# A change to a kernel

A Trainium2 kernel in raw Bass. Each change is traced through the code before it is run; then its result is given, and at the end why.

## The inputs

From the reference program:

~~~python
D_MODEL = 1024
BATCH = 1
SEQ = 256
DEPTH = 2
CTX_LEN = 256
GRID_W = 64
N_MIXERS = 2
N_HEADS = 8
HEAD_DIM = 64
V_DIM = 2 * HEAD_DIM
QK_WIDTH = N_HEADS * 2 * HEAD_DIM
V_WIDTH = N_HEADS * V_DIM
ROPE_THETA = 10000.0
ROPE_PAIRS = HEAD_DIM // 4
N_FOURIER_GROUPS = 4
FOURIER_GROUP = D_MODEL // N_FOURIER_GROUPS
D_FF = 2816
N_MOD = 9
Q_BLOCK = 128
EPS = 1e-6
N_ATTN_LAYERS = (DEPTH + N_MIXERS - 1) // N_MIXERS
N_FOURIER_LAYERS = DEPTH // N_MIXERS
DEPTH_2 = 1
CHUNK = 64
SB_BLOCK = 128
SB_HEADS = 8
SB_HEAD_DIM = 64
SB_WIDTH = SB_HEADS * SB_HEAD_DIM
RET_HEADS = 8
RET_QK_DIM = 64
RET_V_DIM = 128
RET_QK_WIDTH = RET_HEADS * RET_QK_DIM
RET_V_WIDTH = RET_HEADS * RET_V_DIM
IN_COLS = 3 * SB_WIDTH + 2 * RET_QK_WIDTH + 2 * RET_V_WIDTH
N_BRANCHES = 2
ROPE_BASE = 10000.0
N_GROUPS = 4
EXPERTS_PER_GROUP = 4
N_EXPERTS = N_GROUPS * EXPERTS_PER_GROUP
TOP_K_IN_GROUP = 2
D_FF_EXPERT = 512
_drawn_inputs = setup_inputs
def setup_inputs(seed=0):
    out = dict(first_inputs(seed))
    for name, value in second_inputs(seed + 1).items():
        if name != "x":
            out[name + "_2"] = value
    return out
def setup_inputs(seed=0):
    import zlib
    import numpy as np
    out = dict(_drawn_inputs(seed))
    spreads = {}
    factors = {'attn_q_g': 3.68,
     'attn_k_g': 4.026,
     'attn_lam_q1': 3.816,
     'attn_lam_k1': 5.071,
     'attn_lam_q2': 3.929,
     'attn_lam_k2': 8.0,
     'norm_mix_g_2': 2.679,
     'b_gate_2': 6.304,
     'ret_norm_g_2': 5.062,
     'norm_ffn_g_2': 3.184,
     'b_group_router_2': 4.149,
     'b_expert_router_2': 4.061,
     'norm_final_g_2': 2.841}
    for name, (base, spread) in spreads.items():
        noise = np.random.default_rng([zlib.crc32(name.encode()), seed]).standard_normal(out[name].shape)
        drawn = base * np.exp(spread * noise) if base else spread * noise
        out[name] = __import__('jax').numpy.asarray(drawn.astype(out[name].dtype))
    for name, factor in factors.items():
        out[name] = (out[name] * factor).astype(out[name].dtype)
    return out
~~~

## The kernel

This version passes the check below. Parts that the changes do not touch are left out, as marked.

~~~python
from contextlib import ExitStack
import numpy as np
import concourse.bass as bass
from concourse import mybir
F32 = mybir.dt.float32
F32R = mybir.dt.float32r
ALU = mybir.AluOpType
ACT = mybir.ActivationFunctionType
AX_X = mybir.AxisListType.X
P = 128
D = 1024
KD = D // P
SEQ = 256
CTX = 256
BOTH = SEQ + CTX
X_COLS = slice(CTX, BOTH)
# ... lines 17 to 19 left out
U = 4
HEADS = 8
LAM_INIT = 0.2
THIRDS = (8, 8, 6)
FFN_ROUNDS = sum(2 * t // U for t in THIRDS) + len(THIRDS) * KD // U
MOD_W = 256
MOD_UNITS = N_MOD * D // MOD_W
MOD_NEED = 2 * D // MOD_W
# ... lines 28 to 33 stand in the diff
BIG = 1e30
DEC_W = SEQ + P
# ... lines 36 to 55 left out
        at, n = CONST[name]
# ... lines 57 to 68 left out
    before = (i[:, None] < i[None, :]).astype(np.float32)
    put("keep", np.concatenate([before, np.ones((P, P)), before], 1))
    put("first", np.tile(np.array([4.0, 3.0, 2.0, 1.0]), (P, 1)))
# ... lines 72 to 100 left out
    for name, rounds, nk in stream():
# ... lines 102 to 104 left out
def stream():
    def ffn(name):
        for t, size in enumerate(THIRDS):
            yield f"{name}.up{t}", 2 * size // U, KD
            yield f"{name}.down{t}", KD // U, size
# ... lines 110 to 130 left out
def build(nc, t, out):
# ... lines 132 to 136 left out
    with ExitStack() as ctx:
        place = [((nc.sbuf_base + 63) // 64) * 64]
        def sb(name, width, dt=F32, parts=P, at=None):
            where = place[0] if at is None else at
            if at is None:
                place[0] += 32 * -(-width // 8)
                assert place[0] <= 229344 - 32, (name, place[0])
            return nc.alloc_sbuf_tensor_at(name, [parts, width], dt, offset=where)
        def sem(name):
            return ctx.enter_context(nc.semaphore(name))
# ... lines 147 to 153 left out
        nhi = sb("nhi", KD * BOTH, F32R)
        nlo = sb("nlo", KD * BOTH, F32R)
        cst = sb("cst", N_CONST)
        cols = sb("cols", N_COLS)
        csil = sb("csil", 16)
        modc = sb("modc", 3 * 72)
        acol = sb("acol", 3 * 24)
        gcol = sb("gcol", 3 * 24)
        zcol = sb("zcol", KD)
# ... lines 163 to 168 stand in the diff
        nt = sb("nt", 2 * BOTH)
        sg = sb("sg", 2 * BOTH)
        hf = sb("hf", 2 * BOTH)
        region = place[0]
        hhi = sb("hhi", KD * BOTH, F32R)
        hlo = sb("hlo", KD * BOTH, F32R)
        modw_at = place[0]
        modw = sb("modw", 2 * KD * MOD_W)
        macc = sb("macc", U * MOD_W)
# ... lines 178 to 242 left out
        def bank(b, n=512, first=0, parts=slice(0, P)):
            return ps[parts, 512 * b + first:512 * b + first + n]
        modps = bank(7).rearrange("p (b c) -> p b c", c=2)
        landed = [sem(f"landed{u}") for u in range(U)]
        hi_ready = sem("hi_ready")
        lo_ready = sem("lo_ready")
        slab_done = sem("slab_done")
        evacuated = sem("evacuated")
        sg_ready = sem("sg_ready")
        hhi_ready = sem("hhi_ready")
        hlo_ready = sem("hlo_ready")
        mod_landed = [sem(f"mod_landed{s}") for s in range(2)]
        mod_early_landed = [sem(f"mod_early_landed{m}") for m in range(MOD_FIRST)]
# ... lines 256 to 266 stand in the diff
        nhi_ready = sem("nhi_ready")
        nlo_ready = sem("nlo_ready")
        in_x = sem("in_x")
        in_vec = sem("in_vec")
        in_const = sem("in_const")
        vec_turned = sem("vec_turned")
        cols_ready = sem("cols_ready")
        csil_ready = sem("csil_ready")
        eps_ready = sem("eps_ready")
        dve_link = sem("dve_link")
        act_link = sem("act_link")
        out_done = sem("out_done")
        x_rows_turned = sem("x_rows_turned")
        x_turned = sem("x_turned")
        fin_turned = sem("fin_turned")
        fin_copied = sem("fin_copied")
# ... lines 283 to 301 left out
        def const(name, cols_=None):
            at, n = CONST[name]
            return cst[:, at:at + (n if cols_ is None else cols_)]
# ... lines 305 to 307 left out
        def chunk(x, c, width=BOTH, part=slice(0, BOTH)):
            w = (part.stop if part.stop is not None else width) - (part.start or 0)
            return x[:, bass.ds(c * width + (part.start or 0), w)]
        def tok(T):
            return slice(BOTH - T, BOTH)
        def k128(w):
            return w.rearrange("(k p) n -> p k n", p=P)
        def run(eng, rounds, body, peel_first=False):
            first = 0
            if peel_first and rounds > 1:
                body(0, False)
                first = 1
# ... lines 320 to 346 left out
        def _(sp):
            def mod_unit(l, m, dst, landed_):
                sp.dma_start(dst.rearrange("p (k n) -> p k n", k=KD), k128(t["w_mod"][l])[:, :, bass.ds(m * MOD_W, MOD_W)]).then_inc(landed_, 16)
            for i, src in enumerate((t["ctx"], t["x"])):
                for h in range(2):
                    sp.dma_start(xraw[:, (2 * i + h) * D:(2 * i + h + 1) * D], src[0, h * P:(h + 1) * P, :]).then_inc(in_x, 16)
            for m in range(MOD_NEED):
                mod_unit(0, m, mod_early[m][:, :], mod_early_landed[m])
            def slab(r, u, nk, src, first=False):
                if not first:
                    sp.wait_ge(lo_ready, U * (r - 1) + u + 1)
                sp.dma_start(raw[:, u * SLOT:u * SLOT + nk * P].rearrange("p (k n) -> p k n", k=nk), src).then_inc(landed[u], 16)
            def mod_load(q):
                if isinstance(q, int) and q < 0:
                    return
                if isinstance(q, int) and q < MOD_BOTH:
# ... lines 363 to 373 stand in the diff
                    mod_unit(q_layer[0], m, modw[:, s * KD * MOD_W:(s + 1) * KD * MOD_W], mod_landed[s])
            q_layer = [0]
# ... lines 376 to 381 left out
            def ffn(name, w_gu, w_d, mods=False):
                at = 0
                for th, size in enumerate(THIRDS):
                    r0, rounds, _ = ph[f"{name}.up{th}"]
                    cuts = MOD_CUTS[th] if mods else (0, rounds)
                    for i0, i1 in zip(cuts, cuts[1:]):
                        def up(i):
                            for u in range(U):
                                slab(i + r0, u, KD, cols_of(w_gu, 2 * i + (at + u // 2 + (D_FF // P if u % 2 else 0))),
                                     first=r0 + i1 == 1)
                                if mods and u % 2:
                                    mods_beside(i + r0, u // 2, r0 + i0)
                        if i1 - i0 > 1:
                            with sp.Fori(i0, i1) as i:
                                up(i)
                        else:
                            up(i0)
                        if mods and r0 + i0 == 0:
                            for m in range(MOD_NEED, MOD_FIRST):
                                if m == MOD_NEED + 2:
                                    sp.wait_ge(x_rows_turned, 8)
                                mod_unit(0, m, mod_early[m][:, :], mod_early_landed[m])
                    r0, rounds, _ = ph[f"{name}.down{th}"]
                    for i in range(rounds):
                        for u in range(U):
                            c = U * i + u
                            slab(r0 + i, u, size, k128(w_d[at * P:(at + size) * P, :])[:, :, c * P:(c + 1) * P])
                            if mods and u % 2:
                                mods_beside(r0 + i, u // 2, r0 + i)
                    at += size
            ffn("l0f1", t["ffn1_w_gu"][0], t["ffn1_w_d"][0], mods=True)
            def plain(name, w, c0, nk=KD, mods=False):
                r0, rounds, _ = ph[name]
                for i in range(rounds):
                    for u in range(U):
                        c = c0 + U * i + u
                        slab(r0 + i, u, nk, k128(w)[:, :, c * P:(c + 1) * P])
                        if mods and u % 2 and 2 * (2 * (r0 + i) + u // 2 - 3) < MOD_JOBS:
                            mods_beside(r0 + i, u // 2, r0 + i)
# ... lines 421 to 448 left out
            sp.dma_start(wr[:, :].rearrange("p (k n) -> p k n", k=KD)[:, :, 0:4], k128(t["w_group_router_2"][0])).then_inc(S["in_router"], 16)
            sp.dma_start(wr[:, :].rearrange("p (k n) -> p k n", k=KD)[:, :, 4:20], k128(t["w_expert_router_2"][0])).then_inc(S["in_router"], 16)
            sp.dma_start(rbias[:, 0:4], t["b_group_router_2"][0:1, :].to_broadcast([P, 4])).then_inc(S["in_rbias"], 16)
            sp.dma_start(rbias[:, 4:20], t["b_expert_router_2"][0:1, :].to_broadcast([P, 16])).then_inc(S["in_rbias"], 16)
            sp.dma_start(sel[:, :], t["expert_rows"]).then_inc(S["in_sel"], 16)
# ... lines 454 to 465 left out
            sp.wait_ge(fin_copied, KD)
            for h in range(2):
                sp.dma_start(out[0, h * P:(h + 1) * P, :], yt_out[:, h * D:(h + 1) * D]).then_inc(out_done, 16)
            sp.wait_ge(out_done, 32)
        @block.scalar
        def _(act):
# ... lines 472 to 476 left out
            def split_hi(r, u, nk, wait_done=True):
                act.wait_ge(landed[u], 16 * r + 16)
# ... lines 479 to 485 stand in the diff
                        if squares and i == 0 and u == 0:
                            nc.scalar.activation(rootc[:, :], epsc[:, :], ACT.Sqrt)
# ... lines 488 to 502 stand in the diff
                split0()
# ... lines 504 to 525 stand in the diff
                nc.scalar.activation(rstd[:, 0:T], rv_[:, 0:T], ACT.Sqrt).then_inc(rstd_ready, 1)
            def norm_hi(s, T, shift, full=None, between=None):
# ... lines 528 to 538 left out
            def norm(s, T, shift, full=None):
# ... lines 540 to 558 left out
            nc.scalar.activation(csil[:, :], cols[:, 0:16], ACT.Silu).then_inc(csil_ready, 1)
# ... lines 560 to 564 left out
            def mod_row_copy(m):
# ... lines 566 to 568 left out
                nc.scalar.activation(mrow[:, (m % 2) * MOD_W:(m % 2 + 1) * MOD_W], bank(5 + m % 2, MOD_W, parts=slice(0, 2)), ACT.Copy).then_inc(mod_rows_copied, 1)
            for m in range(MOD_NEED):
# ... lines 571 to 574 left out
                    act.wait_ge(mod_first_done, 4)
                if m >= 5:
# ... lines 577 to 583 stand in the diff
            plain("v")
            act.wait_ge(S["lam_sum"], 1)
            nc.scalar.activation(lams[:, 2:4], lams[:, 0:2], ACT.Exp).then_inc(S["lam_exp"], 1)
            act.wait_ge(evacuated, U * ph["wo"][0])
            for h in range(HEADS):
                if h:
                    act.wait_ge(S["qk_ss"], h)
                nc.scalar.activation(sq[:, 0:QKW], qk[:, h * QKW:(h + 1) * QKW], ACT.Square).then_inc(S["qk_sq"], 1)
                act.wait_ge(S["qk_var"], 2 * h + 2)
                nc.scalar.activation(tq[:, :], tr[:, :], ACT.Sqrt).then_inc(S["qk_rstd"], 1)
            for h in range(HEADS):
                for ti in range(4):
# ... lines 596 to 598 left out
                    nc.scalar.activation(ee[:, ti * BOTH:(ti + 1) * BOTH], bank(4 + ti), ACT.Exp, bias=mx[:, ti:ti + 1],
                                         scale=0.125, accum_out=rsum[:, ti:ti + 1]).then_inc(S["exp_done"], 1)
# ... lines 601 to 603 left out
                for b in range(2):
                    nc.scalar.activation(aT[:, 512 * b:512 * b + 512], bank(b), ACT.Copy).then_inc(S["at_copied"], 1)
# ... lines 606 to 610 left out
            nc.scalar.activation(x_half(nhi), oT[:, :].rearrange("p (k n) -> p k n", k=KD), ACT.Copy).then_inc(S["on_hi"], 1)
# ... lines 612 to 664 left out
            for b in range(N_EXPERTS // 2):
                act.wait_ge(S["cmb_ps"], 2 * b + 2)
                nc.scalar.activation(cmb[:, 512 * b:512 * b + 512], bank(4 + b % 4), ACT.Copy).then_inc(S["cmb_done"], 1)
            r0 = ph["moe"][0]
            def expert(e, last):
                for i in range(2):
                    n_k = KD if i == 0 else 4
# ... lines 672 to 683 left out
        def _(dve):
# ... lines 685 to 689 left out
            v = nc.vector
            def split_lo(r, u, nk):
# ... lines 692 to 698 stand in the diff
                        if mods:
# ... lines 700 to 711 stand in the diff
                    run(dve, rounds, body)
            def rows_pairs(name, evac, side=None):
                r0, rounds, nk = ph[name]
                for i in range(rounds):
                    for p in range(2):
                        dve.wait_ge(slab_done, U * (r0 + i) + 2 * p + 2)
                        evac(p, 2 * i + p)
                        for u in (2 * p, 2 * p + 1):
                            split_lo(i + (r0 + 1), u, nk if i < rounds - 1 else next_nk(name))
# ... lines 721 to 747 stand in the diff
                if not (isinstance(h, int) and h < 2):
                    dve.wait_ge(hlo_ready, h - 1)
                if weigh is not None:
                    dve.wait_ge(slab_done, U * r + 2 * p + 2)
                    v.tensor_tensor(f, up, weigh, ALU.mult).then_inc(S["cu_ready"], 1)
                    up = f
                    dve.wait_ge(S["cu_ready"], h + 1 - moe_h0)
                dve.wait_ge(sg_ready, h + 1)
                v.tensor_tensor(f, sg[:, p * BOTH:p * BOTH + T], up, ALU.mult).then_inc(evacuated, 2)
                split0()
                dve.wait_ge(hhi_ready, h + 1)
                v.tensor_tensor(chunk(hlo, j, part=tok(T)), f, chunk(hhi, j, part=tok(T)).bitcast(F32), ALU.subtract).then_inc(hlo_ready, 1)
# ... lines 760 to 766 stand in the diff
                    def up(i, last):
                        n_k = next_nk(key) if last else nk
                        for p in range(2):
                            def split(u):
                                split_lo(i + (r0 + 1), u, n_k)
                                if mods:
                                    mod_job(i + r0, u, i if isinstance(i, int) and r0 == 0 else max(r0, 1))
# ... lines 774 to 780 stand in the diff
                    for i, (col_, at) in enumerate(zip(g, (T - SEQ, 0))):
                        x = chunk(xs, c, part=slice(BOTH - T + at, BOTH - T + at + SEQ))
                        ins = v.scalar_tensor_tensor(out=x, in0=bank(u, SEQ, at), scalar=col_, in1=x, op0=ALU.mult, op1=ALU.add)
                    ins.then_inc(evacuated, 1)
                return evac
# ... lines 786 to 792 stand in the diff
            def norm_apply(s, T, gain, shift):
                dve.wait_ge(rstd_ready, s + 1)
                def lo_of(k):
                    dve.wait_ge(nhi_ready, KD * s + k + 1)
                    for b, at in zip(shift(k), (T - SEQ, 0)):
                        part = slice(BOTH - T + at, BOTH - T + at + SEQ)
# ... lines 799 to 801 left out
                    ins.then_inc(nlo_ready, 1)
                for k in range(KD):
                    if k >= 2:
                        dve.wait_ge(nlo_ready, KD * s + k - 1)
# ... lines 806 to 844 left out
            for i in range(8):
                dve.wait_ge(x_rows_turned, i + 1)
# ... lines 847 to 852 stand in the diff
            dve.wait_ge(mod_first_done, MOD_NEED)
# ... lines 854 to 858 left out
            dve.wait_ge(mod_first_done, MOD_FIRST)
# ... lines 860 to 866 stand in the diff
            dve.wait_ge(mod_copied, 3)
# ... lines 868 to 879 left out
            def norm(s, T, gain, shift):
                norm_var(s, T)
                norm_apply(s, T, gain, shift)
            def keep(dst_of, width):
                def evac(u, c):
# ... lines 885 to 927 left out
            for h in range(HEADS):
# ... lines 929 to 931 left out
                for q in range(2):
# ... lines 933 to 935 left out
                    v.scalar_tensor_tensor(out=e0, in0=e1, scalar=rsum2[:, 2 * q + 1:2 * q + 2], in1=e0, op0=ALU.mult, op1=ALU.add).then_inc(S["a_done"], 1)
# ... lines 937 to 941 left out
            v.tensor_scalar(qk[:, 0:2048], ps[:, 4 * 512:8 * 512], 1.0 / P, EPS, ALU.mult, ALU.add).then_inc(S["on_var"], 1)
# ... lines 943 to 945 left out
            dve.wait_ge(S["on_rstd"], 1)
# ... lines 947 to 964 stand in the diff
            def rows_of(x, width):
                def evac(p, c):
# ... lines 967 to 969 left out
            def gate_in(u, c):
                v.tensor_scalar(gates[:, bass.ds(c * SEQ, SEQ)], bank(u, SEQ), cols[:, bass.ds(c + VEC["b_gate"], 1)], None, ALU.add).then_inc(evacuated, 1)
# ... lines 972 to 980 left out
            for c in range(4):
# ... lines 982 to 992 left out
                v.tensor_tensor(chunk(nlo, c, part=slice(0, SEQ)), bank(2 * (c % 2), SEQ), chunk(nhi, c, part=slice(0, SEQ)).bitcast(F32), ALU.subtract).then_inc(S["w_done"], 1)
# ... lines 994 to 1014 left out
            v.tensor_scalar(rvar[:, :], ps[:, 4 * 512:8 * 512], 1.0 / P, EPS, ALU.mult, ALU.add).then_inc(S["ro_var"], 1)
# ... lines 1016 to 1019 left out
            for h in range(HEADS):
# ... lines 1021 to 1024 left out
                v.tensor_tensor(chunk(nlo, h, part=X_COLS), y, chunk(nhi, h, part=X_COLS).bitcast(F32), ALU.subtract).then_inc(S["ro_lo"], 1)
            def gated(first):
                def evac(u, c):
# ... lines 1028 to 1033 left out
            dve.wait_ge(evacuated, U * ph["wout"][0])
            for c in range(KD):
                g = gates[:, c * SEQ:(c + 1) * SEQ]
# ... lines 1037 to 1043 stand in the diff
                def best(x, out_, n):
                    link(v.reduce_max(n, x, AX_X))
                    link(v.tensor_scalar(tn(h, "eq", 4), x, n, None, ALU.is_ge))
                    link(v.tensor_tensor(tn(h, "eq", 4), tn(h, "eq", 4), const("first"), ALU.mult))
# ... lines 1048 to 1080 left out
            evac = add_to_x(SEQ, lambda c: [1.0])
            def expert(e, last):
                for i in range(2):
                    n_k = KD if i == 0 else 4
                    for p in range(2):
                        hidden_pair(4 * e + (r0 + i), p, SEQ, 4 * e + (moe_h0 + 2 * i + p), 2 * i + p,
                                    lambda: split_lo(4 * e + (r0 + i + 1), 2 * p, n_k),
                                    lambda: split_lo(4 * e + (r0 + i + 1), 2 * p + 1, n_k), weigh=cmb[:, bass.ds(e * SEQ, SEQ)])
                for i in range(2):
# ... lines 1090 to 1095 stand in the diff
            norm_var(8, SEQ)
            dve.wait_ge(rstd_ready, 9)
# ... lines 1098 to 1107 left out
        def _(pe):
            def w_hi(u, k):
                return hi[:, u * SLOT + k * P:u * SLOT + (k + 1) * P]
            def w_lo(u, k):
                return lo[:, u * SLOT + k * P:u * SLOT + (k + 1) * P]
            def ready(r, u, first=False):
# ... lines 1114 to 1129 stand in the diff
                    return x[:, 2 * p * SLOT:2 * (p + 1) * SLOT].rearrange("p (u n) -> p u n", u=2)[:, :, k * P:(k + 1) * P]
                for i in range(rounds):
                    for p in range(2):
                        ready(r0 + i, 2 * p + 1)
                        for b in range(T // P):
                            part = slice(BOTH - T + b * P, BOTH - T + (b + 1) * P)
                            o = bank(2 * p + b // 2, 2 * P, 2 * P * (b % 2)).rearrange("p (u n) -> p u n", u=2)
                            for k in range(KD):
                                h_, l_ = chunk(nhi, k, part=part), chunk(nlo, k, part=part)
# ... lines 1139 to 1141 left out
                        ins.then_inc(slab_done, 2)
# ... lines 1143 to 1149 left out
                    body(i0)
            def plain(name, T=SEQ, xh=nhi, xl=nlo, part=None, squares=None, chunk_ready=None, side=None):
# ... lines 1152 to 1172 stand in the diff
                    ins = pe.matmul(bank(5 + m % 2, MOD_W, parts=slice(0, 2)), csil[:, :].rearrange("p (c k) -> p k c", c=2)[:, k, :],
                                    mod_early[m][:, k * MOD_W:(k + 1) * MOD_W], start=(k == 0), stop=(k == KD - 1))
# ... lines 1175 to 1183 left out
            def mod_sum(r, u, lowest):
                n = U * lowest + u - MOD_LAG
                if n < 0 or n >= MOD_JOBS:
                    return
# ... lines 1188 to 1195 stand in the diff
                    at = 4 * U * r + 4 * (u - MOD_LAG + MOD_FIRST - MOD_BOTH)
                for b in range(2):
                    w = macc[:, a * MOD_W + b * P:a * MOD_W + (b + 1) * P]
                    ins = pe.matmul(ps[:, bass.ds(at + (7 * 512 + 2 * b), 1)], w, const("ones", 1), start=True, stop=True)
                ins.then_inc(mod_summed, 1)
            h_at = [0]
            def ffn(name, T, norm, mods=False, squares=None):
                for th, size in enumerate(THIRDS):
# ... lines 1204 to 1211 stand in the diff
                        up(0, 0, True)
                        rounds_of(1, rounds, lambda i: up(i, 1))
                    elif mods and th == 1:
                        for i in range(rounds):
                            up(i, i)
                    else:
                        rounds_of(0, rounds, up)
                    r0, rounds, nk = ph[f"{name}.down{th}"]
# ... lines 1220 to 1239 stand in the diff
            pe.wait_ge(in_const, 16)
            pe.transpose(bank(6, N_VEC), vrow[0:N_VEC, 0:P], const("ident")[0:N_VEC, 0:N_VEC])
# ... lines 1242 to 1246 left out
            for i in range(8):
                half, tc = i % 2, i // 2
                if i >= 4:
                    pe.wait_ge(x_turned, i - 3)
                for k in range(4):
# ... lines 1252 to 1259 stand in the diff
                    mod_first_rows(m)
                    mod_first_turn(m - 1)
# ... lines 1262 to 1399 left out
            pe.wait_ge(nlo_ready, KD * 8)
# ... lines 1401 to 1405 left out
            for h in range(2):
                pe.wait_ge(S["rt_comb"], h + 1)
                pe.transpose(bank(2, P, h * P, parts=slice(0, N_EXPERTS)), tn(h, "comb", 16), const("ident")).then_inc(S["rt_turned"], 1)
# ... lines 1409 to 1414 left out
            r0 = ph["moe"][0]
            def expert(e, last):
# ... lines 1417 to 1430 stand in the diff
                    pe.wait_ge(fin_copied, k - 3)
                f = nt[:, (k % 2) * BOTH:(k % 2) * BOTH + SEQ]
# ... lines 1433 to 1458 left out
~~~

## The check

Each version is built for the chip and then run in the instruction-level simulator with its race detector on. The run must end, and the outputs must be finite and agree with the reference within bounds. A version can fail by a data race, a semaphore race, a deadlock, NaN or inf, wrong values, a read of memory that it has not written, or a refusal by the build. The simulator fills memory that was never written with NaN and refuses most reads of bytes that still belong to an earlier tile.

## Change 1, to the kernel above

~~~diff
--- before.py
+++ after.py
@@ -28,6 +28,7 @@
 MOD_FIRST = 3 * D // MOD_W
 MOD_BOTH = 2 * D // MOD_W
 MOD_JOBS = 2 * MOD_UNITS - MOD_FIRST + MOD_BOTH
+MOD_SCALED = 6
 MOD_LAG = 3
 N_EXPERTS = 16
 EXP_FF = 512
@@ -163,6 +164,7 @@
         epsc = sb("epsc", 1)
         rootc = sb("rootc", 1)
         sq = sb("sq", 2 * BOTH)
+        sqsum = sb("sqsum", BOTH)
         rs = sb("rs", BOTH)
         rv_ = sb("rv_", BOTH)
         rstd = sb("rstd", BOTH)
@@ -256,11 +258,14 @@
         mod_first_done = sem("mod_first_done")
         mod_rows = sem("mod_rows")
         mod_rows_copied = sem("mod_rows_copied")
-        mod_chain = sem("mod_chain")
+        mod_scaled = sem("mod_scaled")
+        mod_link = sem("mod_link")
+        mod_jobs = sem("mod_jobs")
         mod_summed = sem("mod_summed")
         mod_copied = sem("mod_copied")
         sq_ready = sem("sq_ready")
         sq_used = sem("sq_used")
+        sq_summed = sem("sq_summed")
         var_ready = sem("var_ready")
         rstd_ready = sem("rstd_ready")
         nt_ready = sem("nt_ready")
@@ -363,11 +368,11 @@
                     if q == 0:
                         sp.wait_ge(mod_first_done, MOD_NEED + 2)
                     elif q >= 2:
-                        sp.wait_ge(mod_chain, 2 * KD * (q - 1))
+                        sp.wait_ge(mod_jobs, 2 * (q - 1))
                     mod_unit(0, MOD_FIRST + q, modw[:, (q % 2) * KD * MOD_W:(q % 2 + 1) * KD * MOD_W], mod_landed[q % 2])
                     return
                 for s in range(2):
-                    sp.wait_ge(mod_chain, 2 * KD * q + KD * (s - 1))
+                    sp.wait_ge(mod_jobs, 2 * q + (s - 1))
                     m = 2 * q + (MOD_FIRST - MOD_BOTH + s)
                     if q_layer[0]:
                         m = 2 * q + (MOD_FIRST - MOD_BOTH + s - MOD_UNITS)
@@ -479,7 +484,7 @@
                 if wait_done:
                     act.wait_ge(slab_done, U * (r - 1) + u + 1)
                 nc.scalar.activation(hi[:, u * SLOT:u * SLOT + nk * P], raw[:, u * SLOT:u * SLOT + nk * P], ACT.Copy).then_inc(hi_ready, 1)
-            def plain(name, side=None, squares=None):
+            def plain(name, side=None, squares=None, mods=False):
                 r0, rounds, nk = ph[name]
                 def body(i, last):
                     for u in range(U):
@@ -488,15 +493,25 @@
                         if squares:
                             square(squares[0], squares[1], U * i + u, U * (r0 + i) + u + 1)
                         n_k = next_nk(name) if last else nk
+                        if mods:
+                            mod_scale(i + r0, u, r0 + i)
                         if n_k:
                             split_hi(i + (r0 + 1), u, n_k)
                         if side:
                             side(U * i + u)
-                if side or squares:
+                if side or squares or mods:
                     for i in range(rounds):
                         body(i, i == rounds - 1)
                 else:
                     run(act, rounds, body)
+            def mod_scale(r, u, lowest):
+                if U * lowest < 2 * MOD_BOTH:
+                    return
+                act.wait_ge(mod_landed[u % 2], 32 * r + 16 * (u // 2 - (MOD_BOTH // 2 - 1)))
+                for k in range(MOD_SCALED):
+                    at = ((u % 2) * KD + k) * MOD_W
+                    ins = nc.scalar.activation(modw[:, at:at + MOD_W], modw[:, at:at + MOD_W], ACT.Copy, scale=csil[:, k:k + 1])
+                ins.then_inc(mod_scaled, 1)
             def hidden_pair(r, p, T, j, split0, split1):
                 act.wait_ge(slab_done, U * r + 2 * p + 2)
                 nc.scalar.activation(sg[:, p * BOTH:p * BOTH + T], bank(2 * p, T), ACT.Silu).then_inc(sg_ready, 1)
@@ -504,22 +519,27 @@
                 act.wait_ge(evacuated, U * r + 2 * p + 2)
                 nc.scalar.activation(chunk(hhi, j, part=tok(T)), hf[:, p * BOTH:p * BOTH + T], ACT.Copy).then_inc(hhi_ready, 1)
                 split1()
-            def ffn(name, T, squares=None):
+            def ffn(name, T, squares=None, mods=False):
                 for th, size in enumerate(THIRDS):
                     key = f"{name}.up{th}"
                     r0, rounds, nk = ph[key]
                     def up(i, last):
                         n_k = next_nk(key) if last else nk
                         for p in range(2):
-                            hidden_pair(i + r0, p, T, 2 * i + p, lambda: split_hi(i + (r0 + 1), 2 * p, n_k),
-                                        lambda: split_hi(i + (r0 + 1), 2 * p + 1, n_k))
+                            def split(u):
+                                split_hi(i + (r0 + 1), u, n_k)
+                                if mods:
+                                    mod_scale(i + r0, u, r0)
+                            hidden_pair(i + r0, p, T, 2 * i + p, lambda: split(2 * p), lambda: split(2 * p + 1))
                     run(act, rounds, up)
-                    plain(f"{name}.down{th}", squares=squares if th == len(THIRDS) - 1 else None)
+                    plain(f"{name}.down{th}", squares=squares if th == len(THIRDS) - 1 else None, mods=mods)
             def square(s, T, k, after):
                 if after:
                     act.wait_ge(evacuated, after)
-                if s or k >= 2:
-                    act.wait_ge(sq_used, KD * s + k - 1)
+                if k == 1 and s:
+                    act.wait_ge(sq_summed, s)
+                if k >= 2:
+                    act.wait_ge(sq_used, (KD - 1) * s + k - 1)
                 nc.scalar.activation(sq[:, (k % 2) * BOTH:(k % 2) * BOTH + T], chunk(xs, k, part=tok(T)), ACT.Square).then_inc(sq_ready, 1)
             def norm_root(s, T):
                 act.wait_ge(var_ready, 2 * s + 2)
@@ -577,7 +597,7 @@
                     split_hi(0, m - 5, KD, wait_done=False)
             split_hi(0, 3, KD, wait_done=False)
             norm_hi(0, BOTH, mod_shift((0, 1), 0), between=lambda k: mod_row_copy(MOD_NEED + k // 2) if k % 2 == 0 else None)
-            ffn("l0f1", BOTH, squares=(1, BOTH))
+            ffn("l0f1", BOTH, squares=(1, BOTH), mods=True)
             norm(1, BOTH, mod_shift((0, 1), 1))
             plain("k")
             plain("q")
@@ -692,7 +712,17 @@
                 dve.wait_ge(hi_ready, U * r + u + 1)
                 s = slice(u * SLOT, u * SLOT + nk * P)
                 v.tensor_tensor(lo[:, s], raw[:, s], hi[:, s].bitcast(F32), ALU.subtract).then_inc(lo_ready, 1)
-            def plain(name, evac, mods=False, side=None):
+            def add_square(s, T, k):
+                dve.wait_ge(sq_ready, KD * s + k + 1)
+                acc, x = sqsum[:, 0:T], sq[:, (k % 2) * BOTH:(k % 2) * BOTH + T]
+                if k == 1:
+                    if s:
+                        dve.wait_ge(sq_summed, s)
+                    v.tensor_tensor(acc, sq[:, 0:T], x, ALU.add).then_inc(sq_used, 2)
+                else:
+                    dve.wait_ge(sq_used, (KD - 1) * s + k)
+                    v.tensor_tensor(acc, acc, x, ALU.add).then_inc(sq_used, 1)
+            def plain(name, evac, mods=False, side=None, squares=None):
                 r0, rounds, nk = ph[name]
                 def body(i, last):
                     for u in range(U):
@@ -700,12 +730,14 @@
                             mod_job(i + r0, u, r0)
                         dve.wait_ge(slab_done, U * i + (U * r0 + u + 1))
                         evac(u, U * i + u)
+                        if squares and U * i + u >= 2:
+                            add_square(squares[0], squares[1], U * i + u - 1)
                         n_k = next_nk(name) if last else nk
                         if n_k:
                             split_lo(i + (r0 + 1), u, n_k)
                         if side:
                             side(U * i + u)
-                if mods or side:
+                if mods or side or squares:
                     for i in range(rounds):
                         body(i, i == rounds - 1)
                 else:
@@ -721,27 +753,40 @@
                         if side:
                             side(2 * i + p)
             def mod_job(r, u, lowest):
-                both = U * lowest < 2 * MOD_BOTH
-                slot = u // 2 if both else u % 2
-                cond = u % 2 if both else 0
-                if both:
-                    dve.wait_ge(mod_landed[slot], 16 * r + 16)
-                else:
-                    dve.wait_ge(mod_landed[slot], 32 * r + 16 * (u // 2 - (MOD_BOTH // 2 - 1)))
-                if lowest:
-                    dve.wait_ge(mod_summed, U * r + (u - (U - 1)))
-                w = modw[:, slot * KD * MOD_W:(slot + 1) * KD * MOD_W]
-                acc = macc[:, u * MOD_W:(u + 1) * MOD_W]
-                base = KD * U * r + KD * u
-                for k in range(KD):
-                    wk_ = w[:, k * MOD_W:(k + 1) * MOD_W]
-                    c = csil[:, KD * cond + k:KD * cond + k + 1]
-                    if k == 0:
-                        ins = v.tensor_scalar(acc, wk_, c, None, ALU.mult)
-                    else:
-                        dve.wait_ge(mod_chain, base + k)
-                        ins = v.scalar_tensor_tensor(out=acc, in0=wk_, scalar=c, in1=acc, op0=ALU.mult, op1=ALU.add)
-                    ins.then_inc(mod_chain, 1)
+                def acc(u):
+                    return macc[:, u * MOD_W:(u + 1) * MOD_W]
+                if U * lowest < 2 * MOD_BOTH:
+                    if u % 2 == 0:
+                        return
+                    p = u // 2
+                    dve.wait_ge(mod_landed[p], 16 * r + 16)
+                    if lowest:
+                        dve.wait_ge(mod_summed, U * r + (u - (U - 1)))
+                    base = 4 * (KD - 1) * r + 2 * (KD - 1) * p
+                    for k in range(KD):
+                        wk_ = modw[:, (p * KD + k) * MOD_W:(p * KD + k + 1) * MOD_W]
+                        for cond in range(2):
+                            a, c = acc(u - 1 + cond), csil[:, KD * cond + k:KD * cond + k + 1]
+                            if k == 0:
+                                ins = v.tensor_scalar(a, wk_, c, None, ALU.mult)
+                            else:
+                                dve.wait_ge(mod_link, base + 2 * k + (cond - 1))
+                                ins = v.scalar_tensor_tensor(out=a, in0=wk_, scalar=c, in1=a, op0=ALU.mult, op1=ALU.add)
+                            if k < KD - 1:
+                                ins.then_inc(mod_link, 1)
+                    ins.then_inc(mod_jobs, 2)
+                    return
+                job = U * r + u
+                rest = KD - MOD_SCALED
+                w = modw[:, (u % 2) * KD * MOD_W:(u % 2 + 1) * KD * MOD_W]
+                dve.wait_ge(mod_scaled, job + (1 - 2 * MOD_BOTH))
+                for k in range(rest):
+                    wk_ = w[:, (MOD_SCALED + k) * MOD_W:(MOD_SCALED + k + 1) * MOD_W]
+                    v.scalar_tensor_tensor(out=wk_, in0=wk_, scalar=csil[:, MOD_SCALED + k:MOD_SCALED + k + 1], in1=w[:, k * MOD_W:(k + 1) * MOD_W],
+                                           op0=ALU.mult, op1=ALU.add).then_inc(mod_link, 1)
+                dve.wait_ge(mod_link, rest * job + (rest + 2 * MOD_BOTH * (KD - 1 - rest)))
+                dve.wait_ge(mod_summed, job - (U - 1))
+                v.reduce_sum(acc(u), w[:, rest * MOD_W:].rearrange("p (k n) -> p n k", n=MOD_W), AX_X).then_inc(mod_jobs, 1)
             def hidden_pair(r, p, T, h, j, split0, split1, weigh=None):
                 f = hf[:, p * BOTH:p * BOTH + T]
                 up = bank(2 * p + 1, T)
@@ -760,7 +805,7 @@
                 split1()
             h_at = [0]
             moe_h0 = 4 * sum(THIRDS)
-            def ffn(name, T, gate, mods=False):
+            def ffn(name, T, gate, squares, mods=False):
                 for th, size in enumerate(THIRDS):
                     key = f"{name}.up{th}"
                     r0, rounds, nk = ph[key]
@@ -774,7 +819,7 @@
                             hidden_pair(i + r0, p, T, 2 * i + (h_at[0] + p), 2 * i + p, lambda: split(2 * p), lambda: split(2 * p + 1))
                     run(dve, rounds, up, peel_first=mods and th == 0)
                     h_at[0] += size
-                    plain(f"{name}.down{th}", add_to_x(T, gate), mods=mods)
+                    plain(f"{name}.down{th}", add_to_x(T, gate), mods=mods, squares=(squares, T) if th == len(THIRDS) - 1 else None)
             def add_to_x(T, gate):
                 def evac(u, c):
                     g = gate(c)
@@ -786,7 +831,7 @@
             def gates_of(sets, s):
                 return lambda c: [gcol[:, bass.ds(24 * k + 8 * s + c, 1)] for k in sets]
             def norm_var(s, T):
-                dve.wait_ge(sq_used, KD * s + KD)
+                dve.wait_ge(sq_summed, s + 1)
                 v.tensor_scalar(rs[:, 0:T], bank(4, T), 1.0 / D, EPS, ALU.mult, ALU.add).then_inc(var_ready, 1)
                 dve.wait_ge(var_ready, 2 * s + 1)
                 v.reciprocal(rv_[:, 0:T], rs[:, 0:T]).then_inc(var_ready, 1)
@@ -847,6 +892,8 @@
                 half, tc = i % 2, i // 2
                 dst = xs[:, :].rearrange("p (k n) -> p k n", k=KD)[:, 4 * half:4 * half + 4, tc * P:(tc + 1) * P]
                 v.tensor_copy(dst, bank(i % 4).rearrange("p (k n) -> p k n", k=4)).then_inc(x_turned, 1)
+            for k in range(1, KD - 1):
+                add_square(0, BOTH, k)
             norm_var(0, BOTH)
             for u in range(U):
                 split_lo(0, u, KD)
@@ -860,7 +907,7 @@
             take_mod(XC, 0, 16, 24)
             dve.wait_ge(mod_copied, 2)
             gate_cols(XC, 0)
-            ffn("l0f1", BOTH, gates_of((0, 1), 0), mods=True)
+            ffn("l0f1", BOTH, gates_of((0, 1), 0), 1, mods=True)
             norm_var(1, BOTH)
             dve.wait_ge(mod_summed, MOD_JOBS)
             take_mod(XC, 0, 24, 40)
@@ -947,18 +994,18 @@
             v.scalar_tensor_tensor(out=oT[:, :], in0=oT[:, :], scalar=gqk[:, 0:1], in1=qk[:, 0:2048], op0=ALU.mult, op1=ALU.mult).then_inc(S["on_full"], 1)
             dve.wait_ge(S["on_hi"], 1)
             v.tensor_tensor(x_half(nlo), oT[:, :].rearrange("p (k n) -> p k n", k=KD), x_half(nhi).bitcast(F32), ALU.subtract).then_inc(S["on_lo"], 1)
-            plain("wo", add_to_x(SEQ, gates_of((0,), 1)))
+            plain("wo", add_to_x(SEQ, gates_of((0,), 1)), squares=(2, SEQ))
             norm(2, SEQ, mod_gain((0,), 2), mod_shift((0,), 2))
-            ffn("l0f2", SEQ, gates_of((0,), 2))
+            ffn("l0f2", SEQ, gates_of((0,), 2), 3)
             norm(3, SEQ, mod_gain((2,), 0), mod_shift((2,), 0))
-            ffn("l1f1", SEQ, gates_of((2,), 0))
+            ffn("l1f1", SEQ, gates_of((2,), 0), 4)
             norm(4, SEQ, mod_gain((2,), 1), mod_shift((2,), 1))
             for c in range(KD):
                 dve.wait_ge(S["f_hi"], c + 1)
                 v.tensor_tensor(chunk(nlo, c, part=X_COLS), bank(4 + c % 4, SEQ), chunk(nhi, c, part=X_COLS).bitcast(F32), ALU.subtract).then_inc(S["f_lo"], 1)
-            plain("fourier", add_to_x(SEQ, gates_of((2,), 1)))
+            plain("fourier", add_to_x(SEQ, gates_of((2,), 1)), squares=(5, SEQ))
             norm(5, SEQ, mod_gain((2,), 2), mod_shift((2,), 2))
-            ffn("l1f2", SEQ, gates_of((2,), 2))
+            ffn("l1f2", SEQ, gates_of((2,), 2), 6)
             norm(6, SEQ, vec_gain("norm_mix"), no_shift)
             def chunks_of(x):
                 return keep(lambda c: x[:, bass.ds(c * SEQ, SEQ)], SEQ)
@@ -1037,7 +1084,7 @@
                 v.tensor_tensor(g, g, gates[:, (KD + c) * SEQ:(KD + c + 1) * SEQ], ALU.add).then_inc(S["gate_raw"], 1)
                 dve.wait_ge(S["mix_hi"], c + 1)
                 v.tensor_tensor(chunk(nlo, c, part=X_COLS), g, chunk(nhi, c, part=X_COLS).bitcast(F32), ALU.subtract).then_inc(S["mix_lo"], 1)
-            plain("wout", add_to_x(SEQ, lambda c: [1.0]))
+            plain("wout", add_to_x(SEQ, lambda c: [1.0]), squares=(7, SEQ))
             norm(7, SEQ, vec_gain("norm_ffn"), no_shift)
             dve.wait_ge(S["in_rbias"], 32)
             for h in range(2):
@@ -1090,6 +1137,8 @@
                     for u in range(U):
                         dve.wait_ge(slab_done, 16 * e + (U * (r0 + 2 + i) + u + 1))
                         evac(u, U * i + u)
+                        if last and U * i + u >= 2:
+                            add_square(8, SEQ, U * i + u - 1)
                         if i == 0 or not last:
                             split_lo(4 * e + (r0 + 2 + i + 1), u, 4 if i == 0 else KD)
             run(dve, N_EXPERTS, expert)
@@ -1114,16 +1163,26 @@
                 pe.wait_ge(lo_ready, U * r + u + 1)
                 if not first:
                     pe.wait_ge(evacuated, U * (r - 1) + u + 1)
-            def slab(r, u, nk, T, xh, xl, part, first=False, chunk_ready=None):
+            def slab(r, u, nk, T, xh, xl, part, first=False):
                 ready(r, u, first)
                 for k in range(nk):
-                    if chunk_ready:
-                        chunk_ready(k)
                     h_, l_ = chunk(xh, k, part=part), chunk(xl, k, part=part)
                     pe.matmul(bank(u, T), w_hi(u, k), h_, start=(k == 0), stop=False)
                     pe.matmul(bank(u, T), w_hi(u, k), l_, start=False, stop=False)
                     ins = pe.matmul(bank(u, T), w_lo(u, k), h_, start=False, stop=(k == nk - 1))
                 ins.then_inc(slab_done, 1)
+            def first_pair(r, nk, T, xh, xl, part, chunk_ready, first=False):
+                for u in range(2):
+                    ready(r, u, first)
+                for k in range(nk):
+                    chunk_ready(k)
+                    h_, l_ = chunk(xh, k, part=part), chunk(xl, k, part=part)
+                    for u in range(2):
+                        pe.matmul(bank(u, T), w_hi(u, k), h_, start=(k == 0), stop=False)
+                        pe.matmul(bank(u, T), w_hi(u, k), l_, start=False, stop=False)
+                        ins = pe.matmul(bank(u, T), w_lo(u, k), h_, start=False, stop=(k == nk - 1))
+                        if k == nk - 1:
+                            ins.then_inc(slab_done, 1)
             def rows_pairs(name, T, side=None):
                 r0, rounds, _ = ph[name]
                 def two_slabs(x, p, k):
@@ -1152,21 +1211,23 @@
                 r0, rounds, nk = ph[name]
                 def body(i, first=False):
                     for u in range(U):
-                        slab(i + r0, u, nk, T, xh, xl, part or tok(T), chunk_ready=chunk_ready if first and u == 0 else None)
-                        if squares and (u or i):
-                            norm_sum(squares[0], squares[1], U * i + u - 1)
+                        if chunk_ready and first and u < 2:
+                            if u == 0:
+                                first_pair(r0, nk, T, xh, xl, part or tok(T), chunk_ready)
+                        else:
+                            slab(i + r0, u, nk, T, xh, xl, part or tok(T))
                         if side:
                             side(U * i + u)
-                if squares or side:
+                if side:
                     for i in range(rounds):
                         body(i, i == 0)
-                    if squares:
-                        norm_sum(squares[0], squares[1], KD - 1)
                 elif chunk_ready:
                     body(0, True)
                     rounds_of(1, rounds, body)
                 else:
                     rounds_of(0, rounds, body)
+                if squares:
+                    norm_sum(*squares)
             def mod_first_rows(m):
                 pe.wait_ge(mod_early_landed[m], 16)
                 for k in range(KD):
@@ -1188,8 +1249,9 @@
                 a = (u - MOD_LAG) % U
                 if n == 0:
                     pe.wait_ge(mod_copied, 2)
-                pe.wait_ge(mod_chain, KD * U * r + KD * (u - MOD_LAG + 1))
-                if n < 2 * MOD_BOTH:
+                both = n < 2 * MOD_BOTH
+                pe.wait_ge(mod_jobs, U * r + (u - MOD_LAG + 1 + (1 if both and n % 2 == 0 else 0)))
+                if both:
                     s = (u - MOD_LAG) % 2
                     at = 2 * U * r + (2 * (u - MOD_LAG - s) + 4 * MOD_FIRST + s)
                 else:
@@ -1204,8 +1266,12 @@
                     r0, rounds, nk = ph[f"{name}.up{th}"]
                     def up(i, lowest=0, first=False):
                         for u in range(U):
-                            ready_ = (lambda k: pe.wait_ge(nlo_ready, KD * norm + k + 1)) if first and u == 0 else None
-                            slab(i + r0, u, nk, T, nhi, nlo, tok(T), isinstance(i, int) and r0 + i == 0, ready_)
+                            start = isinstance(i, int) and r0 + i == 0
+                            if first and u < 2:
+                                if u == 0:
+                                    first_pair(r0, nk, T, nhi, nlo, tok(T), normed(norm), start)
+                            else:
+                                slab(i + r0, u, nk, T, nhi, nlo, tok(T), start)
                             if mods:
                                 mod_sum(i + r0, u, r0 + lowest)
                     if th == 0:
@@ -1220,20 +1286,24 @@
                     for i in range(rounds):
                         for u in range(U):
                             c = U * i + u
-                            ready_ = (lambda k: pe.wait_ge(hlo_ready, h_at[0] + k + 1)) if c == 0 else None
-                            slab(r0 + i, u, nk, T, hhi, hlo, tok(T), chunk_ready=ready_)
+                            if c < 2:
+                                if c == 0:
+                                    first_pair(r0, nk, T, hhi, hlo, tok(T), lambda k: pe.wait_ge(hlo_ready, h_at[0] + k + 1))
+                            else:
+                                slab(r0 + i, u, nk, T, hhi, hlo, tok(T))
                             if mods:
                                 mod_sum(r0 + i, u, r0 + i)
-                            if squares and th == len(THIRDS) - 1 and c:
-                                norm_sum(squares[0], squares[1], c - 1)
                     h_at[0] += size
                 if squares:
-                    norm_sum(squares[0], squares[1], KD - 1)
+                    norm_sum(*squares)
                 for u in range(MOD_LAG if mods else 0):
                     mod_sum(FFN_ROUNDS, u, FFN_ROUNDS)
-            def norm_sum(s, T, k):
-                pe.wait_ge(sq_ready, KD * s + k + 1)
-                pe.matmul(bank(4, T), const("ones"), sq[:, (k % 2) * BOTH:(k % 2) * BOTH + T], start=(k == 0), stop=(k == KD - 1)).then_inc(sq_used, 1)
+            def norm_sum(s, T):
+                pe.wait_ge(sq_used, (KD - 1) * (s + 1))
+                pe.matmul(bank(4, T), const("ones"), sqsum[:, 0:T], start=True, stop=False)
+                pe.wait_ge(sq_ready, KD * (s + 1))
+                last = (KD - 1) % 2 * BOTH
+                pe.matmul(bank(4, T), const("ones"), sq[:, last:last + T], start=False, stop=True).then_inc(sq_summed, 1)
             def normed(s):
                 return lambda k: pe.wait_ge(nlo_ready, KD * s + k + 1)
             pe.wait_ge(in_vec, 16 * N_VEC_DMAS)
@@ -1252,8 +1322,7 @@
                     at = tc * D + (4 * half + k) * P
                     ins = pe.transpose(bank(i % 4, P, k * P), xraw[:, at:at + P], const("ident"))
                 ins.then_inc(x_rows_turned, 1)
-            for k in range(KD):
-                norm_sum(0, BOTH, k)
+            norm_sum(0, BOTH)
             for m0, m1 in ((0, MOD_NEED), (MOD_NEED, MOD_FIRST)):
                 mod_first_rows(m0)
                 for m in range(m0 + 1, m1):
@@ -1417,14 +1486,12 @@
                 for i in range(2):
                     for u in range(U):
                         slab(4 * e + (r0 + i), u, KD, SEQ, nhi, nlo, X_COLS)
+                first_pair(4 * e + (r0 + 2), 4, SEQ, hhi, hlo, X_COLS, lambda k: pe.wait_ge(hlo_ready, 4 * e + (h_at[0] + k + 1)))
                 for i in range(2):
-                    for u in range(U):
-                        ready_ = (lambda k: pe.wait_ge(hlo_ready, 4 * e + (h_at[0] + k + 1))) if i == u == 0 else None
-                        slab(4 * e + (r0 + 2 + i), u, 4, SEQ, hhi, hlo, X_COLS, chunk_ready=ready_)
-                        if last and (i or u):
-                            norm_sum(8, SEQ, U * i + u - 1)
+                    for u in range(0 if i else 2, U):
+                        slab(4 * e + (r0 + 2 + i), u, 4, SEQ, hhi, hlo, X_COLS)
             run(pe, N_EXPERTS, expert)
-            norm_sum(8, SEQ, KD - 1)
+            norm_sum(8, SEQ)
             for k in range(KD):
                 pe.wait_ge(nt_ready, KD * 8 + k + 1)
                 if k >= 4:
~~~

### Trace

1. Hunks in the diff's order.
 - Constants: MOD_SCALED=6.
 - Allocations: sqsum, [128,512] F32.
 - Semaphores: mod_chain goes; mod_scaled, mod_link, mod_jobs and sq_summed come.
 - SP: the mod_load waits move to mod_jobs.
 - ACT plain: new mods flag and mod_scale, reading and writing modw in place with scale csil.
 - ACT ffn and square: mod_scale after split_hi; waits on sq_used and sq_summed.
 - ACT main: l0f1 gets mods=True.
 - DVE: add_square into sqsum; plain gets squares; mod_job is rewritten over modw and macc; ffn passes squares.
 - DVE: norm_var waits on sq_summed; the callers pass squares; the prologue and the moe tail call add_square.
 - PE: slab loses chunk_ready; first_pair interleaves banks 0 and 1; plain, ffn and moe use it.
 - PE: mod_sum waits on mod_jobs; norm_sum becomes two matmuls into bank 4.

2. Numbers. KD=8, U=4, MOD_UNITS=36, MOD_NEED=8, MOD_FIRST=12, MOD_BOTH=8, MOD_JOBS=72-12+8=68. FFN_ROUNDS = (4+4+3)+6 = 17, and 17*4=68. l0f1 rounds: up0 0-3, down0 4-5, up1 6-9, down1 10-11, up2 12-14, down2 15-16. Jobs 0-15 are the "both" jobs; jobs 16-67 go through mod_scale.

3. sqsum adds 2048 bytes; the total cannot be formed, because allocations are left out. The sb assertion bounds it.

4. SP waits on mod_jobs. For q<8, slot q%2 was last used by unit q-2, and `2 * (q - 1)` counts units 0 to q-2. For q=8, s=0 the wait is 15; the counter moves 14 to 16, so unit 7 is finished and slot 0 is free. For q=9, s=0 the wait is 17, so job 16 (slot 0) has ended. The reuse is covered.

5. mod_link. Each both unit gives 2*(KD-1)=14, and base = 28r+14p agrees. At k=1, cond=0 the wait is base+1; cond=1 gives base+2, and each waits for its own accumulator. Eight units give 112. Job 16 waits for 2*16+(2+16*5)=114, which is 112 plus its two. Exact.

6. Does the new reduction add the right terms? ACT scales chunks 0-5. DVE makes chunk 6 = 6*c6 + chunk 0, and chunk 7 = 7*c7 + chunk 1. The reduction from column 512 takes chunks 2-7. All eight products are counted once. Layer 1 and layer 0 alike use csil columns 0-7, which cond 0 already used. This closes.

7. mod_sum. An even both job n waits for n+2, because the pair arrives as an increment of 2 on the last instruction; an odd one waits for n+1. Later jobs wait for n+1. Job j waits `mod_summed >= j-3`, so jobs up to j-4 are summed and macc slot j%4 is free.

8. Squares. For one s, sq_ready gives 8 and sq_used gives 2+5=7 (k=1 to 6). norm_sum waits 7(s+1), then 8(s+1), and reads sq slot 1 for k=7. square k>=2 waits 7s+k-1: for k=2 that is 7s+1, satisfied by the increment of 2 once slots 0 and 1 were read. For k=3 it is 7s+2. k=7 waits 7s+6, meaning k=5 was added. k=1 waits sq_summed before overwriting slot 1. The value k=0 at s+1 overwrites slot 0, whose last reader in the square sums was the add of k=6, and norm_sum saw that add; intervening norm work orders ACT behind it. This holds.

9. first_pair. Before it, ready(r,0) and ready(r,1) need lo_ready and evacuated from the previous round only. In a down round DVE takes mod_job(r,0), which needs mod_summed 4r-3, given after slab (r-1,3). mod_job(r,1) needs 4r-2, given by mod_sum(r,0) behind first_pair, which does not need it. No cycle arises there. In each bank the start at k=0 opens one group and banks 0 and 1 differ, so the interleaving does not clear bits of the other.

10. Can ACT and DVE wait on each other through mod_scaled in an up round? Take round 6. ACT: Silu, split_hi(7,0), mod_scale(6,0), then wait evacuated 26. DVE: multiply with increment of evacuated, split_lo(7,0), mod_job(6,0) waiting mod_scaled 24-15=9. ACT has given 8 for jobs 16-23, and mod_scale(6,0) precedes ACT's evacuated wait. It advances. mod_scale(6,0) itself needs the q=12 load. The body of mods_beside is left out; the printed guard `2 * (2 * (r0 + i) + u // 2 - 3)` points to q=2r+p-3, placing it after slab(7,3), whose lo_ready 28 comes from the preceding round.

11. Down rounds without squares, round 4. ACT body: mod_scale(4,0), then split_hi(5,0). DVE body: `mod_job(i + r0, u, r0)`, then the slab_done wait, evac, split_lo. DVE waits mod_scaled>=1, and ACT gives it without waiting for this round's evac. It advances.

12. Down2 has both flags: `plain(f"{name}.down{th}", squares=squares if th == len(THIRDS) - 1 else None, mods=mods)`, with l0f1 called with squares=(1, BOTH) and mods=True. Is ACT's order still compatible? At r=15, i=0, u=0 ACT runs `square(squares[0], squares[1], U * i + u, U * (r0 + i) + u + 1)`. With after = 61 this issues `act.wait_ge(evacuated, after)`. Only behind it stands `mod_scale(i + r0, u, r0 + i)`.

13. DVE at the same place: mod_job(15,0), job 60, waits mod_scaled >= 60+1-16 = 45. ACT has scaled jobs 16-59, which is 44. The 45th increment comes from mod_scale(15,0). DVE's evac(0,0), which raises evacuated from 60 to 61, stands after mod_job in the queue.

14. Could evacuated reach 61 otherwise? Rounds 0-14 give exactly 4 each, 60 in all, as PE's ready demands `U * (r - 1) + u + 1`. The 61st is add_to_x in down2 on DVE. Could mod_scaled reach 45 otherwise? Only mod_scale increments it. ACT waits for evacuated 61, DVE for mod_scaled 45, and each gives its increment after its wait. Before the change mod_job waited on mod_landed from SP, so ACT's square wait was harmless.

15. Weighing. The accounts of steps 4 to 9 close. The cycle of steps 12 to 14 depends on no timing, and no earlier certain fault was found in rounds 0-14. The expected first failure is a hang in round 15 of l0f1, with ACT and DVE stopped on each other.

Verdict before the run: it deadlocks (chance of passing: 3 in 100).

### Result

The version deadlocked.

~~~text
DeadlockException: Deadlock detected!
simulate(): machine quiescent with 22 timeline(s) still parked — deadlock:
  core 0 I-10344: parked on SemWait { wait: SyncWait { sync_type: semaphore, id: 130, ant_name: Some("mod_jobs"), wait_mode: sem_ge_imm, wait_value: Some(61), wait_reg: None }, receive_overhead_ns: 29 }
  core 0 I-17446: parked on SemWait { wait: SyncWait { sync_type: semaphore, id: 96, ant_name: Some("barrier_Pool_Activation_PE_DVE_SP_gather"), wait_mode: sem_ge_imm, wait_value: Some(4), wait_reg: None }, receive_overhead_ns: 8 }
  core 0 I-2199: parked on SemWait { wait: SyncWait { sync_type: semaphore, id: 107, ant_name: Some("evacuated"), wait_mode: sem_ge_imm, wait_value: Some(61), wait_reg: None }, receive_overhead_ns: 8 }
[cut]
~~~

## Trying a fix

Steps 12 to 14 found this. The message's `evacuated` 61 is the ACT `square` wait; `mod_jobs` 61 is PE's `mod_sum(15,3)`, starved by job 60. ACT must give `mod_scaled` 45 first, so `mod_scale` belongs before `square`. The list is cut and shows no `mod_scaled` wait.

~~~diff
--- before.py
+++ after.py
@@ -489,4 +489,6 @@
                 def body(i, last):
                     for u in range(U):
+                        if mods:
+                            mod_scale(i + r0, u, r0 + i)
                         if squares and i == 0 and u == 0:
                             nc.scalar.activation(rootc[:, :], epsc[:, :], ACT.Sqrt)
@@ -494,6 +496,4 @@
                             square(squares[0], squares[1], U * i + u, U * (r0 + i) + u + 1)
                         n_k = next_nk(name) if last else nk
-                        if mods:
-                            mod_scale(i + r0, u, r0 + i)
                         if n_k:
                             split_hi(i + (r0 + 1), u, n_k)
~~~

`mod_scale(15,0)` now waits only for its load, so `mod_scaled` reaches 45, job 60 ends and evac raises `evacuated` to 61. Job 62 needs the load likely placed behind slab(17,1), whose `lo_ready` 66 comes from split (16,1) in round 15, so no new cycle shows. The counts stay unchanged. The remaining risk is code after round 15, never yet run: later square sums, `first_pair` in the experts, and left-out lines. Chance of passing: 86 in 100.

The patched version passed the check.

The pass confirms that moving `mod_scale` ahead of `square` removes the deadlock and that the later counts hold in the simulator; the patched version was not run on a chip. The patch cures the fault by reordering one queue and adds no wait. It gives up the place of `square` before `mod_scale` in down2. Moving DVE's `mod_job` behind `evac` and `add_square` would be another place, not tried. The forecast's place for job 62's load is an inference, since the body of `mods_beside` is left out.

## Why change 1 failed

The rule comes from the code: an increment that stands in a queue behind an unmet wait cannot help to meet that wait. The Trainium skill's PSUM page calls the ScalarE and VectorE queues strict FIFO. Before the change `mod_job` waited only for SP's loads, PE's sums and its own `mod_chain`, so DVE reached its evacuation whatever ACT's `square` was waiting for. On a chip (not run) the same two waits could never be met, so it would hang too.

The trace in hindsight. The forecast before the change was right, and steps 12 to 14 decided it; their counts hold on a recount. Step 10 places the q=12 load by a guard while the body of `mods_beside` is left out, so it rests on inference. Step 3 leaves the space total to the assertion, and step 8 leaves the ordering before the next k=0 square to norm work partly left out. The failing run was built and got to round 15, so space and the earlier rounds' progress are settled for it. The patched version's pass settles the later counts for the check.

To carry over. When an in-order engine takes over part of a job that another engine waits for, list that engine's earlier waits in every phase, including one that combines two optional flags, and check that none needs an increment that the waiting engine issues later.
